# A change to a kernel

A Trainium2 kernel in Tile. Each change is traced through the code before it is run; then its result is given, and at the end why.

## The inputs

From the reference program:

~~~python
D_MODEL = 1024
BATCH = 1
SEQ = 256
DEPTH = 2
CHUNK = 128
N_SGU_GROUPS = 8
SGU_WIDTH = D_MODEL
SGU_GROUP = SGU_WIDTH // N_SGU_GROUPS
DIFF_HEAD_DIM = 64
N_DIFF_HEADS = D_MODEL // (2 * DIFF_HEAD_DIM)
DIFF_QK_WIDTH = N_DIFF_HEADS * 2 * DIFF_HEAD_DIM
DIFF_V_WIDTH = N_DIFF_HEADS * 2 * DIFF_HEAD_DIM
Q_BLOCK = 128
ROPE_THETA = 10000.0
N_BRANCH = 2
IN_WIDTH = 2 * SGU_WIDTH + 2 * DIFF_QK_WIDTH + DIFF_V_WIDTH + N_BRANCH * D_MODEL
SPLITS = [SGU_WIDTH, 2 * SGU_WIDTH, 2 * SGU_WIDTH + DIFF_QK_WIDTH,
          2 * SGU_WIDTH + 2 * DIFF_QK_WIDTH,
          2 * SGU_WIDTH + 2 * DIFF_QK_WIDTH + DIFF_V_WIDTH]
D_FF = 2816
ALPHA = (2.0 * DEPTH) ** 0.25
BETA = (8.0 * DEPTH) ** -0.25
LN_EPS = 1e-5
kernel_name = "hybrid_sgu_diffattn_macaron_deepnorm"
_drawn_inputs = setup_inputs
def setup_inputs(seed: int = 0) -> dict:
    key = jax.random.key(seed)
    ks = jax.random.split(key, 20)
    f32 = jnp.float32
    nrm = lambda k, shape, s: jax.random.normal(k, shape, f32) * s
    x = jax.random.normal(ks[0], (BATCH, SEQ, D_MODEL), f32)
    w_in = nrm(ks[1], (DEPTH, D_MODEL, IN_WIDTH), D_MODEL ** -0.5)
    gate_b = nrm(ks[2], (DEPTH, N_BRANCH, D_MODEL), 0.02)
    sgu_ln_g = 1.0 + nrm(ks[3], (DEPTH, SGU_WIDTH), 0.02)
    sgu_ln_b = nrm(ks[4], (DEPTH, SGU_WIDTH), 0.02)
    sgu_w = nrm(ks[5], (DEPTH, N_SGU_GROUPS, CHUNK, CHUNK), CHUNK ** -0.5)
    sgu_b = 1.0 + nrm(ks[6], (DEPTH, N_SGU_GROUPS, CHUNK), 0.02)
    lam = nrm(ks[7], (DEPTH, 4, DIFF_HEAD_DIM), 0.1)
    diff_ln_g = 1.0 + nrm(ks[8], (DEPTH, 2 * DIFF_HEAD_DIM), 0.02)
    w_branch = jnp.concatenate([
        nrm(ks[9], (DEPTH, 1, SGU_WIDTH, D_MODEL), BETA * SGU_WIDTH ** -0.5),
        nrm(ks[10], (DEPTH, 1, DIFF_V_WIDTH, D_MODEL), BETA * DIFF_V_WIDTH ** -0.5)], axis=1)
    w_out = nrm(ks[11], (DEPTH, D_MODEL, D_MODEL), BETA * D_MODEL ** -0.5)
    ffn_w1 = nrm(ks[12], (DEPTH, 2, D_MODEL, D_FF), D_MODEL ** -0.5)
    ffn_w3 = nrm(ks[13], (DEPTH, 2, D_MODEL, D_FF), D_MODEL ** -0.5)
    ffn_w2 = nrm(ks[14], (DEPTH, 2, D_FF, D_MODEL), BETA * D_FF ** -0.5)
    ln_g = 1.0 + nrm(ks[15], (DEPTH, 3, D_MODEL), 0.02)
    ln_b = nrm(ks[16], (DEPTH, 3, D_MODEL), 0.02)
    return {"x": x, "w_in": w_in, "gate_b": gate_b, "sgu_ln_g": sgu_ln_g,
            "sgu_ln_b": sgu_ln_b, "sgu_w": sgu_w, "sgu_b": sgu_b, "lam": lam,
            "diff_ln_g": diff_ln_g, "w_branch": w_branch, "w_out": w_out,
            "ffn_w1": ffn_w1, "ffn_w3": ffn_w3, "ffn_w2": ffn_w2,
            "ln_g": ln_g, "ln_b": ln_b}
def setup_inputs(seed=0):
    import zlib
    import numpy as np
    out = dict(_drawn_inputs(seed))
    spreads = {}
    factors = {'gate_b': 8.0,
     'sgu_ln_g': 161.768,
     'sgu_ln_b': 161.522,
     'sgu_b': 96.049,
     'lam': 3.78,
     'diff_ln_g': 33.259}
    for name, (base, spread) in spreads.items():
        noise = np.random.default_rng([zlib.crc32(name.encode()), seed]).standard_normal(out[name].shape)
        drawn = base * np.exp(spread * noise) if base else spread * noise
        out[name] = __import__('jax').numpy.asarray(drawn.astype(out[name].dtype))
    for name, factor in factors.items():
        out[name] = (out[name] * factor).astype(out[name].dtype)
    return out
~~~

## The kernel

This version passes the check below.

~~~python
import math
from contextlib import ExitStack, contextmanager, nullcontext
import numpy as np
import concourse.bass as bass
import concourse.tile as tile
from concourse import mybir
from concourse._compat import with_exitstack
from concourse.masks import make_causal_mask, make_identity
F32 = mybir.dt.float32
F32R = mybir.dt.float32r
BF16 = mybir.dt.bfloat16
I32 = mybir.dt.int32
U16 = mybir.dt.uint16
AF = mybir.ActivationFunctionType
ALU = mybir.AluOpType
AX = mybir.AxisListType
P = 128
D = 1024
T = 256
NT = T // P
KT = D // P
DEPTH = 2
DFF = 2816
FT = DFF // P
NB = 5
FB = 4 * NB
FA = FB - 4
HEADS = 8
HD = 64
GROUPS = 8
ALPHA = (2.0 * DEPTH) ** 0.25
EPS = 1e-5
CH = 2048
HC = CH // 2
NEG = -1e30
TAIL = 8
ROPE_THETA = 10000.0
STEP = 1000
WARM = 37
BIG = 3e38
RAW, HL = 4, 8
RSQRT_START = -554050368.0
def lambda_init(layer):
    return 0.8 - 0.6 * math.exp(-0.3 * layer)
@with_exitstack
def trunk(ctx, tc, x, xT, w13a, w13b, w2, wb, wqk, wu, wg, wgr, wbr, wbrr, wo, gateb, gatebr, sgug, sgub, sguwT, sgubias, lam, diffg,
          lng, lnb, lngT, lnbT, cosT, sinT, out):
    nc = tc.nc
    V, A, G, PE = nc.vector, nc.scalar, nc.gpsimd, nc.tensor
    ctx.enter_context(tc.manual_schedule(engines={mybir.EngineType.PE}))
    const = ctx.enter_context(tc.tile_pool(name="const", bufs=1))
    raw_pool = ctx.enter_context(tc.tile_pool(name="raw", bufs=RAW))
    hi_pool = ctx.enter_context(tc.tile_pool(name="hi", bufs=HL))
    lo_pool = ctx.enter_context(tc.tile_pool(name="lo", bufs=HL))
    xs = ctx.enter_context(tc.tile_pool(name="xs", bufs=2))
    act = ctx.enter_context(tc.tile_pool(name="act", bufs=26))
    res = ctx.enter_context(tc.tile_pool(name="res", bufs=2))
    tmp = ctx.enter_context(tc.tile_pool(name="tmp", bufs=2))
    small = ctx.enter_context(tc.tile_pool(name="small", bufs=3))
    psum = ctx.enter_context(tc.tile_pool(name="psum", bufs=4, space=bass.MemoryType.PSUM))
    serial = [0]
    def name(s):
        serial[0] += 1
        return f"{s}_{serial[0]}"
    def bank():
        return psum.tile([P, 512], F32, tag="main", name=name("bank"))
    def side_bank():
        return psum.tile([P, 512], F32, tag="side", name=name("sbank"))
    def slots(s, n, dtype=F32):
        return [act.tile([P, 512], dtype, tag="slot", name=name(s)) for _ in range((n + 1) // 2)]
    def view(tiles, per=2):
        return lambda k: tiles[k // per][:, (k % per) * T : (k % per + 1) * T]
    def both(k):
        return x_cat[k // 4][:, k % 4]
    def parts(f):
        return (lambda k: f(k)[:, :T]), (lambda k: f(k)[:, T:])
    def t512(s, n=3):
        return tmp.tile([P, 512], F32, tag="main", name=name(s), bufs=n)
    def s512(s, n=4):
        return tmp.tile([P, 512], F32, tag="side", name=name(s), bufs=n)
    def sm(s, n, dtype=F32, bufs=2):
        return small.tile([P, n], dtype, tag=f"{s}{n}", name=name(s), bufs=bufs)
    chunk = [0]
    def step():
        chunk[0] += 1
        tc.cur_priority = chunk[0] * STEP
    tc.cur_priority = 0
    @contextmanager
    def soon():
        was = tc.cur_priority
        tc.cur_priority = max(0, was - 2 * STEP)
        yield
        tc.cur_priority = was
    clock = [0.0]
    tasks = []
    def beat(w):
        clock[0] += w
        for task in list(tasks):
            if task[0] <= clock[0]:
                turn(task)
    def turn(task):
        try:
            task[0] = clock[0] + next(task[1])
        except StopIteration:
            tasks.remove(task)
    def beside(task, delay):
        tasks.append([clock[0] + delay, task])
    def finish_tasks():
        while tasks:
            for task in list(tasks):
                turn(task)
    gate, behind_norm, sooner = [], [None], []
    latest, added, emptied, silu, turned_by, loaded, spread = [None, None], [None], [None], [None], [None], [None], [None]
    def behind(ins):
        return tc.issue_after(ins) if ins is not None else nullcontext()
    def stream(src, width=CH, sub=HC, lent=(), after=(None, None), pool=()):
        step()
        raw = raw_pool.tile([P, CH], F32, tag="raw", name=name("raw"))
        for g in gate:
            g[0] -= 1
        while len(gate) > 1 and gate[1][0] < 0:
            gate.pop(0)
        with behind(gate[0][1] if gate and gate[0][0] < 0 else None):
            loaded[0] = nc.sync.dma_start(raw[:, :width], src).ins
        out = []
        first = sooner.pop() if sooner else latest
        for o in range(0, width, HC):
            eng = G if o // HC in pool else V
            if o // HC in lent:
                hi, lo = ([act.tile([P, 512], F32R, tag="slot", name=name(n)) for _ in range(2)] for n in ("lhi", "llo"))
                at = [(hi[j], lo[j]) for j in range(2)]
            else:
                hi = hi_pool.tile([P, HC], F32R, tag="hi", name=name("whi"))
                lo = lo_pool.tile([P, HC], F32R, tag="lo", name=name("wlo"))
                at = [(hi[:, p : p + sub], lo[:, p : p + sub]) for p in range(0, HC, sub)]
            for p, (h, w) in zip(range(0, HC, sub), at):
                r = raw[:, o + p : o + p + sub]
                with behind(first[0]):
                    A.activation(h, r, AF.Copy)
                with behind(after[o // HC] or (first[1] if eng is V else None)):
                    eng.tensor_tensor(out=w, in0=r, in1=h.bitcast(F32), op=ALU.subtract)
            out.append((hi, lo))
        return out
    def planes(v):
        return v.bitcast(U16).rearrange("p (w c) -> p w c", w=2)
    def numbers(v):
        return v.bitcast(U16).rearrange("p (c w) -> p w c", w=2)
    def parted(src, out):
        for w in range(2):
            G.tensor_copy(out=planes(out)[:, w], in_=numbers(src)[:, w])
    def moved(src, out):
        return nc.sync.dma_start(out.bitcast(U16).rearrange("p (k t) -> p k t", t=P), src.bitcast(U16),
                                 transpose=True).ins
    def joined(src, out, eng):
        for w in range(2):
            eng.tensor_copy(out=numbers(out)[:, w], in_=planes(src)[:, w])
    def transposed(src, out, via, lead, first, second, eng):
        if lead:
            yield lead
        with behind(behind_norm[0] if lead else None):
            parted(src, out)
        yield first
        with behind(loaded[0]):
            moved(out, via)
        yield second
        joined(via, out, eng)
    def split(hi, lo, src, eng=V, after=(None, None)):
        with behind(after[0]):
            a = A.activation(hi, src, AF.Copy).ins
        with behind(after[1]):
            return a, eng.tensor_tensor(out=lo, in0=src, in1=hi.bitcast(F32), op=ALU.subtract).ins
    def rsqrt(v, eps):
        ve, y = sm("ve", 1), sm("yi", 1, I32)
        V.tensor_scalar(out=ve, in0=v, scalar1=eps, scalar2=None, op0=ALU.add)
        V.tensor_scalar(out=y, in0=ve.bitcast(I32), scalar1=-0.5, scalar2=RSQRT_START, op0=ALU.mult, op1=ALU.add)
        y = y.bitcast(F32)
        for e in (-26 / 27, -8 / 9, -2 / 3):
            a, z = sm("nwa", 1), sm("nwy", 1)
            V.tensor_scalar(out=a, in0=y, scalar1=y, scalar2=ve, op0=ALU.mult, op1=ALU.mult)
            V.tensor_scalar(out=z, in0=a, scalar1=3.0 * 2.0 ** e, scalar2=y, op0=ALU.subtract, op1=ALU.mult)
            y = z
        return y
    def rsqrt4(v, scale):
        ve, y = sm("ve", 4), sm("yi", 4, I32)
        G.tensor_scalar(out=ve, in0=v, scalar1=scale, scalar2=None, op0=ALU.mult)
        G.tensor_scalar(out=y, in0=ve.bitcast(I32), scalar1=-0.5, scalar2=RSQRT_START, op0=ALU.mult, op1=ALU.add)
        y = y.bitcast(F32)
        for e in (-26 / 27, -8 / 9, -2 / 3):
            a, z = sm("nwa", 4), sm("nwy", 4)
            G.tensor_tensor(out=a, in0=y, in1=y, op=ALU.mult)
            G.tensor_tensor(out=a, in0=a, in1=ve, op=ALU.mult)
            G.tensor_scalar(out=a, in0=a, scalar1=3.0 * 2.0 ** e, scalar2=None, op0=ALU.subtract)
            G.tensor_tensor(out=z, in0=a, in1=y, op=ALU.mult)
            y = z
        return y
    def three(ps, xh, xl, w_hi, w_lo, start, stop):
        for n, (w, xx) in enumerate([(w_hi, xh), (w_lo, xh), (w_hi, xl)]):
            PE.matmul(ps, xx, w, start=start and n == 0, stop=stop and n == 2)
    def gemm_a2(srcs, xc, zs, rs=lambda: s512("r"), scale=1.0):
        b, got = [], []
        for src in srcs:
            got += stream(src)
            for hi, _ in got[-2:]:
                b.append(bank())
                for k in range(KT):
                    PE.matmul(b[-1], hi[:, k * P : (k + 1) * P], xc(k), start=k == 0, stop=False)
                beat(0.65)
        for n, (_, lo) in enumerate(got):
            s = slice(n % 2 * T, (n % 2 + 1) * T)
            if n % 2 == 0:
                r, z = rs(), zs(n // 2)
            for k in range(KT):
                PE.matmul(b[n][:, :T], lo[:, k * P : (k + 1) * P], xc(k)[:, :T], start=False, stop=k == KT - 1)
            emptied[0] = A.activation(r[:, s], b[n][:, T:], AF.Copy, scale=scale).ins
            if scale == 1.0:
                a = V.tensor_tensor(out=z[:, s], in0=b[n][:, :T], in1=r[:, s], op=ALU.add)
            else:
                a = V.scalar_tensor_tensor(out=z[:, s], in0=b[n][:, :T], scalar=scale, in1=r[:, s], op0=ALU.mult,
                                           op1=ALU.add)
            added[0] = a.ins
            beat(0.35)
            if n % 2:
                yield n // 2, z
    def rows_b(ps, t, k0, piece, xh, xl, kts, c0=0, n=512, first=0):
        hi, lo = piece
        for j in range(2):
            k, o = k0 + j, j * 512 + c0
            wh, wl = (w[j][:, c0 : c0 + n] if isinstance(w, list) else w[:, o : o + n] for w in (hi, lo))
            three(ps[:, :n], xh(k)[:, t * P : (t + 1) * P], xl(k)[:, t * P : (t + 1) * P], wh, wl,
                  k == first, k == (first - 1) % kts)
        beat(n / 1024)
    def gemm_b(src, kts, xh, xl, done, tail=4, last=()):
        blocks = [[(bank(), c, n) for c, n in (last if t else ()) or ((0, 512),)] for t in range(NT)]
        held = []
        for c in range(0, kts, 4):
            nk = min(4, kts - c)
            for i, piece in enumerate(stream(src[:, c * 512 : (c + nk) * 512], nk * 512)):
                k = c + 2 * i
                if k >= kts - tail:
                    held.append((k, piece))
                    continue
                for t in range(NT):
                    for ps, o, n in blocks[t]:
                        rows_b(ps, t, k, piece, xh, xl, kts, o, n)
        for t in range(NT):
            for ps, o, n in blocks[t]:
                for k, piece in held:
                    rows_b(ps, t, k, piece, xh, xl, kts, o, n)
                done(t, ps[:, :n], o, n)
    def gemm_b2(srcs, xh, xl, done, norm=None, second=(0, 1), each=None):
        lent, after = [()] * 4, [(None, None)] * 4
        if norm:
            lent = [(0, 1), (0,), (), ()]
            after[1:3] = (None, None if norm.front == 1 else norm.ends[0]), [norm.ends[0]] * 2
        ps = [[bank() for _ in range(2)] for _ in range(NT)]
        got = [[None] * 4 for _ in range(2)]
        for t in range(NT):
            order = second if t else (0, 1)
            for c in order:
                if norm:
                    norm.ready(t, c)
                    after[3] = [norm.ends[1]] * 2
                for m in range(2):
                    n = 2 * c + m
                    if t == 0:
                        got[m][2 * c : 2 * c + 2] = stream(srcs[m][:, c * CH : (c + 1) * CH], sub=512, lent=lent[n],
                                                           after=after[n], pool=(1,) if norm and norm.front == 1 and n == 1 else ())
                    for i in range(2 * c, 2 * c + 2):
                        rows_b(ps[t][m], t, 2 * i, got[m][i], xh, xl, KT, first=order[0] * KT // 2)
                    if each and c == order[1]:
                        each(t, m, ps[t][m])
            with behind(latest[0] if t == 0 else None):
                done(t, ps[t])
    def gemm_first(srcs, done):
        step()
        ps = [[bank() for _ in range(2)] for _ in range(NT)]
        raw = [[raw_pool.tile([P, CH], F32, tag="raw", name=name("raw")) for _ in range(2)] for _ in range(2)]
        for k0, nk in ((0, 1), (1, 1), (2, 1), (3, 1), (4, 2), (6, 2)):
            xr = slots("xraw", 2)[0][:, : nk * T]
            nc.sync.dma_start(xr, xT[:, k0 * T : (k0 + nk) * T])
            c, k = k0 // 4, k0 % 4
            if nk == 2 or k % 2 == 0:
                w = [[p.tile([P, HC], F32R, tag=n, name=name("w" + n)) for p, n in ((hi_pool, "hi"), (lo_pool, "lo"))]
                     for _ in range(2)]
            for m in range(2):
                (A if k0 + m == 0 else nc.sync).dma_start(raw[c][m][:, k * 512 : (k + nk) * 512],
                                                          srcs[m][:, k0 * 512 : (k0 + nk) * 512])
            x = x_cat[c][:, k : k + nk]
            split(x[:, :, :T], x[:, :, T:], xr.rearrange("p (k t) -> p k t", k=nk))
            ws = [[[v[:, (k + j) % 2 * 512 : (k + j) % 2 * 512 + 512] for v in w[m]] for m in range(2)]
                  for j in range(nk)]
            for j in range(nk):
                for m in range(2):
                    split(*ws[j][m], raw[c][m][:, (k + j) * 512 : (k + j + 1) * 512])
            end = k0 + nk == KT
            for ts in ((0,), (1,)) if end else ((0, 1),):
                for j in range(nk):
                    for m in range(2):
                        hi, lo = ws[j][m]
                        for y, o in ((hi, 0), (hi, T), (lo, 0)):
                            for t in ts:
                                PE.matmul(ps[t][m], x[:, j, o + t * P : o + (t + 1) * P], y,
                                          start=k0 + j == 0 and o == 0 and y is hi,
                                          stop=k0 + j == KT - 1 and y is lo)
                        beat(0.25 * len(ts))
                if end:
                    done(ts[0], ps[ts[0]])
    warm = const.tile([P, P], BF16, name="warm")
    V.memset(warm, 0.0)
    A.activation(sm("first", 1), warm[:, :1], AF.Silu)
    b = side_bank()
    for _ in range(WARM):
        PE.matmul(b[:, :P], warm, warm, start=True, stop=True)
    x_cat = [xs.tile([P, 4, 512], F32R, tag="x", name=name("x")) for _ in range(2)]
    ident = const.tile([P, P], F32, name="ident")
    make_identity(nc, ident)
    mask = const.tile([P, T], F32, name="mask")
    cos_t = const.tile([P, T], F32, name="cos_t")
    sin_t = const.tile([P, T], F32, name="sin_t")
    dgs = const.tile([P, DEPTH], F32, name="dgs")
    gbh = const.tile([P, DEPTH, 2, KT], F32, name="gbh")
    ln_g, ln_b = (const.tile([P, DEPTH, 3, KT], F32, name=n) for n in ("ln_g", "ln_b"))
    neg_lam = []
    x_tok = [res.tile([P, D], F32, tag="y", name=name("xtok")) for _ in range(NT)]
    def setup(after):
        G.memset(mask[:, :P], 0.0)
        make_causal_mask(nc, mask[:, P:], NEG)
        lam_t = s512("lam").rearrange("p (l f d) -> p l f d", l=DEPTH, f=4)
        for dst, src in ((x_tok[0], x[:P, :]), (x_tok[1], x[P:, :]), (cos_t, cosT), (sin_t, sinT), (dgs, diffg),
                         (gbh, gateb), (ln_g, lngT), (ln_b, lnbT), (lam_t, lam.partition_broadcast(P))):
            first = dst
            while len(first.shape) > 2:
                first = first[:, 0]
            V.tensor_copy(first[:, :1], after)
            G.dma_start(dst, src)
        yield 12
        with behind(added[0]):
            V.tensor_scalar(out=gbh, in0=gbh, scalar1=0.5, scalar2=None, op0=ALU.mult)
        pr = s512("lampr").rearrange("p (l f d) -> p l f d", l=DEPTH, f=4)[:, :, :2]
        for j in range(2):
            with behind(added[0]):
                V.tensor_tensor(out=pr[:, :, j], in0=lam_t[:, :, 2 * j], in1=lam_t[:, :, 2 * j + 1], op=ALU.mult)
        ls = const.tile([P, DEPTH, 2], F32, name="ls")
        V.tensor_reduce(out=ls, in_=pr, op=ALU.add, axis=AX.X)
        A.activation(ls, ls, AF.Exp)
        for l in range(DEPTH):
            nl = const.tile([P, 1], F32, name=f"neg_lam{l}")
            V.tensor_scalar(out=nl, in0=ls[:, l, 1:2], scalar1=ls[:, l, 0:1], scalar2=-lambda_init(l),
                            op0=ALU.subtract, op1=ALU.add)
            neg_lam.append(nl)
            with behind(added[0]):
                V.tensor_scalar(out=dgs[:, l : l + 1], in0=dgs[:, l : l + 1], scalar1=1.0 - lambda_init(l),
                                scalar2=None, op0=ALU.mult)
    def bc_load(src, after):
        t = res.tile([P, D], F32, tag="bc", name=name("bc"), bufs=2)
        V.tensor_copy(t[:, :1], after)
        spread[0] = G.dma_start(t, src.partition_broadcast(P)).ins
        return t
    class Norm:
        def __init__(self, l, i, scale, eps, after, last=False):
            self.scale, self.eps, self.last, self.done, self.front = scale, eps, last, set(), i
            self.ends, self.xhi, self.xlo = [None] * NT, {}, {}
            self.gT, self.bT = (v[:, l, i] for v in (ln_g, ln_b))
            self.y = x_tok
            self.group = 256 if last else 512
            self.st = [sm("st", D // self.group * 6, bufs=2) for _ in range(NT)]
            self.g, self.b = bc_load(lng[l, i], after), bc_load(lnb[l, i], after)
            if last:
                A.activation(self.g, self.g, AF.Copy, scale=-0.5)
                self.minus = s512("minus")
                A.activation(self.minus[:, :P], ident, AF.Copy, scale=-1.0)
                self.eps_t = self.minus[:, 2 * P : 2 * P + 1]
                V.memset(self.eps_t, eps)
                with behind(silu[0]):
                    A.activation(sm("first", 1), mask[:, :1], AF.Sqrt)
            else:
                self.via = []
                self.x = [xs.tile([P, 4, 512], F32R, tag="x", name=name("x")) for _ in range(2)]
        def part(self, t, c, ps):
            s = slice(c, c + ps.shape[1])
            with behind(self.xlo.get((0, 0)) if c else None):
                V.scalar_tensor_tensor(out=self.y[t][:, s], in0=self.y[t][:, s], scalar=self.scale, in1=ps,
                                       op0=ALU.mult, op1=ALU.add)
            for o in range(s.start, s.stop, self.group):
                g = o // self.group * 6
                V.bn_stats(out=self.st[t][:, g : g + 6], in_=self.y[t][:, o : o + self.group])
            if self.last and t == NT - 1 and s.stop < D:
                V.tensor_tensor(out=self.y[t][:, s], in0=self.y[t][:, s], in1=self.g[:, s], op=ALU.mult)
        def finish(self, t, waits):
            y = self.y[t]
            mv = sm("mv", 2)
            V.bn_aggr(out=mv, in_=self.st[t])
            if not self.last:
                r = rsqrt(mv[:, 1:2], self.eps)
                halves = slice(0, 512), slice(512, D)
                if t:
                    self.via += [t512("nvia") for _ in halves]
                for h in (0, 1) if t else (1, 0):
                    s = halves[h]
                    with behind(self.ends[t]):
                        self.ends[t] = V.tensor_scalar(out=y[:, s], in0=y[:, s], scalar1=mv[:, 0:1], scalar2=r,
                                                       op0=ALU.subtract, op1=ALU.mult).ins
                    if t:
                        self.ends[t] = self.plane(V, t, h, 1)
                if t == 0:
                    self.via.append(s512("nvia"))
                    for w in range(2):
                        self.ends[t] = self.plane(V, 0, 1, w)
                    beside(self.turned(waits), 0)
                else:
                    beside(self.sent(), 1.2)
                    beside(self.tokens(1), 10.8)
                return
            cuts = [slice(*c) for c in ((768, D), (512, 768), (0, 512))]
            ve, sd, r, a = (sm(n, 1) for n in ("ve", "nwy", "nwa", "nwy"))
            G.tensor_scalar(out=ve, in0=mv[:, 1:2], scalar1=self.eps, scalar2=None, op0=ALU.add)
            A.activation(sd, mv[:, 1:2], AF.Sqrt, bias=self.eps_t)
            rows = [y[:, s] for s in cuts]
            if t == NT - 1:
                rows[1:] = [side_bank()[:, : s.stop - s.start] for s in cuts[1:]]
                for b, s in zip(rows[1:], cuts[1:]):
                    PE.matmul(b, ident, y[:, s], start=True, stop=False)
                diag = self.minus[:, P : 2 * P]
                A.activation(diag, self.minus[:, :P], AF.Copy, scale=mv[:, 0:1])
                for b, s in zip(rows[1:], cuts[1:]):
                    PE.matmul(b, diag, self.g[:, s], start=False, stop=True)
            for s in cuts[: 1 if t == NT - 1 else 3]:
                V.scalar_tensor_tensor(out=y[:, s], in0=y[:, s], scalar=mv[:, 0:1], in1=self.g[:, s],
                                       op0=ALU.subtract, op1=ALU.mult)
            V.reciprocal(out=r, in_=sd)
            V.tensor_scalar(out=a, in0=r, scalar1=r, scalar2=ve, op0=ALU.mult, op1=ALU.mult)
            V.tensor_scalar(out=r, in0=a, scalar1=3.0, scalar2=r, op0=ALU.subtract, op1=ALU.mult)
            for n, (s, v) in enumerate(zip(cuts, rows)):
                V.scalar_tensor_tensor(out=y[:, s], in0=v, scalar=r, in1=self.b[:, s], op0=ALU.mult, op1=ALU.add)
                (nc.sync, A)[n % 2].dma_start(out[t * P : (t + 1) * P, s], y[:, s])
        def plane(self, eng, t, h, w):
            p, y = planes(self.via[2 * t + h - 1])[:, w], numbers(self.y[t][:, h * 512 : (h + 1) * 512])[:, w]
            return (A.activation(p, y, AF.Copy) if eng is A else eng.tensor_copy(out=p, in_=y)).ins
        def turned(self, wait):
            yield wait
            b = side_bank()
            for k in range(4):
                PE.transpose(b[:, k * P : (k + 1) * P], self.y[0][:, k * P : (k + 1) * P], ident)
            self.affine(0, 0, b, s512("xf"), (4,))
            yield 9
            yield from self.tokens(0)
        def tokens(self, t):
            with behind(added[0] if self.front else self.xlo[1, 1]):
                for v, op in ((self.g, ALU.mult), (self.b, ALU.add)):
                    V.tensor_tensor(out=self.y[t], in0=self.y[t], in1=v, op=op)
            yield 0
        def sent(self):
            two = [s512("ntwo")]
            with behind(loaded[0]):
                gate.append([3, moved(self.via[0], two[0])])
            yield 0.2
            self.affine(0, 1, self.via[0], self.via[0], (2, 2), two[0])
            with soon():
                for h in range(2):
                    self.plane(A, 1, h, 0)
            yield 0.4
            two += [s512("ntwo") for _ in range(2)]
            for h in range(2):
                last = moved(self.via[1 + h], two[1 + h])
            gate.append([2, last])
            yield 0.7
            self.affine(1, 0, self.via[1], self.via[1], (1, 1, 2), two[1])
            yield 1.7
            self.affine(1, 1, self.via[2], self.via[2], (2, 2), two[2])
        def affine(self, t, h, src, xf, pieces, two=None):
            self.done.add((t, h))
            k = 0
            with soon():
                for n in pieces:
                    if two is not None and k % 2 == 0:
                        for w in range(2):
                            i, o = planes(two)[:, w, k * P : (k + 2) * P], numbers(src)[:, w, k * P : (k + 2) * P]
                            if (t, h) == (1, 0):
                                V.tensor_copy(out=o, in_=i)
                            elif w:
                                behind_norm[0] = G.tensor_copy(out=o, in_=i).ins
                            else:
                                A.activation(o, i, AF.Copy)
                    for j in range(k, k + n):
                        s, f = slice(j * P, (j + 1) * P), slice(h * 4 + j, h * 4 + j + 1)
                        A.activation(xf[:, s], src[:, s], AF.Identity, scale=self.gT[:, f], bias=self.bT[:, f])
                    hi, lo = (self.x[h][:, k : k + n, o + t * P : o + (t + 1) * P] for o in (0, T))
                    last = split(hi, lo, xf[:, k * P : (k + n) * P].rearrange("p (k t) -> p k t", k=n),
                                 G if (t, h) == (0, 1) else V)
                    k += n
            self.xhi[t, h], self.xlo[t, h] = last
            if (t, h) == (1, 1):
                latest[:] = last
                sooner.append((self.xhi[0, 1], self.xlo[1, 0]))
        def ready(self, t, h):
            assert (t, h) in self.done, (t, h)
        def close(self):
            nonlocal x_cat
            if not self.last:
                x_cat = self.x
            return self
    def ffn(l, f, i, norm, last=False):
        xh, xl = parts(both)
        h_hi = [act.tile([P, 512], F32R, tag="slot", name=name("hhi")) for _ in range(FT // 2)]
        h_lo = [act.tile([P, 512], F32R, tag="slot", name=name("hlo")) for _ in range(FT // 2)]
        hh, hl = view(h_hi), view(h_lo)
        def front(n, wait):
            def done(t, ps):
                pool, tag = ((act, "val"), (res, "bc"))[n % 2]
                p = pool.tile([P, D], F32, tag=tag, name=name("planes"), bufs=2).rearrange("p (w c) -> p w c", w=2)
                s = p[:, 1]
                with behind(norm.xhi[1, 0] if norm and (n, t) == (0, 0) else None):
                    silu[0] = A.activation(s, ps[0], AF.Silu).ins
                added[0] = V.tensor_tensor(out=s, in0=s, in1=ps[1], op=ALU.mult).ins
                beside(turned(n, t, s, p, wait[t]), 0)
                if norm is None and (n, t) == (1, 0):
                    beside(setup(s[:, :1]), 0)
            return done
        def turned(n, t, s, p, wait):
            lead = 3.5 if n == 0 and norm else 0
            yield from transposed(s, p[:, 0], p[:, 1], lead, wait - lead, 0.6, G)
            x = p[:, 0].rearrange("p (k t) -> p k t", k=4)
            yield 0.6
            for j in range(2):
                k = (n * 4 if n < NB - 1 else FT - 4) // 2 + j
                hi, lo = (v[k].rearrange("p (k t) -> p k t", k=2)[:, :, t * P : (t + 1) * P] for v in (h_hi, h_lo))
                f = x[:, 2 * j : 2 * j + 2]
                with behind(silu[0]):
                    A.activation(hi, f, AF.Copy)
                with behind(added[0]):
                    V.tensor_tensor(out=lo, in0=f, in1=hi.bitcast(F32), op=ALU.subtract)
        for n in range(NB):
            srcs = [w13b[l, f, m * NB + n] for m in range(2)]
            if n == 0 and norm is None:
                gemm_first(srcs, front(n, (10.3, 10.3)))
            else:
                gemm_b2(srcs, xh, xl, front(n, (13.3, 10.3)), norm=norm if n == 0 else None)
        for j in range(FA, FT - 4, 2):
            for m, z in gemm_a2([w13a[l, f, j - FA + m] for m in range(2)], both, lambda m: t512("silu")):
                s = z[:, :T]
                silu[0] = A.activation(s, s, AF.Silu).ins
                V.tensor_tensor(out=s, in0=s, in1=z[:, T:], op=ALU.mult)
                split(hh(j + m), hl(j + m), s)
        ln = Norm(l, i, 2.0 * ALPHA, 4.0 * EPS, s[:, :1], last)
        gemm_b(w2[l, f, 0], FT, hh, hl, lambda t, p, c, n: ln.part(t, 0, p))
        def done(t, p, c, n):
            ln.part(t, 512 + c, p)
            if c + n == 512:
                ln.finish(t, 1.9)
        gemm_b(w2[l, f, 1], FT, hh, hl, done, tail=14, last=((0, 256), (256, 256)) if last else ())
        return ln.close()
    def mixer(l, i, norm):
        xh, xl = parts(both)
        V_, VAL_ = 0, 1
        val = [act.tile([P, 2, 512], F32, tag="val", name=name("val"), bufs=2) for _ in range(NT)]
        def got_val(t, ps):
            for h in range(2):
                with behind(norm.xhi[1, 0]):
                    A.activation(val[t][:, h], ps[h], AF.Copy)
        gemm_b2([wb[l, VAL_, 0], wb[l, VAL_, 1]], xh, xl, got_val, norm=norm)
        hb = slots("hb", 2 * KT, F32R)
        def rope(src, scale):
            (_, z), = gemm_a2([src], both, lambda m: slots("z", 2)[0], lambda: t512("r"), scale)
            sw, r = t512("swap"), slots("qk", 2)[0]
            for h in range(2):
                nc.sync.dma_start(sw[h::2, :], z[1 - h :: 2, :])
            r3, z3, s3 = (v.rearrange("p (j t) -> p j t", j=2) for v in (r, z, sw))
            c, s = (v.unsqueeze(1).to_broadcast([P, 2, T]) for v in (cos_t, sin_t))
            V.tensor_tensor(out=r3, in0=z3, in1=c, op=ALU.mult)
            turned_by[0] = G.tensor_tensor(out=s3, in0=s3, in1=s, op=ALU.mult).ins
            def rest():
                with behind(added[0]):
                    V.tensor_tensor(out=r, in0=r, in1=sw, op=ALU.add)
                yield 0
            beside(rest(), 1.55)
            return r
        def attend(hp, qT, kT):
            mx, sums = sm("mx", 8), sm("sums", 8)
            c4 = sm("c", 4)
            rc = sm("rc", 4)
            def rows(z, m, j, o, n):
                return z[m * HD : (m + 1) * HD, j * T + o : j * T + o + n]
            def scores(t):
                nk = (t + 1) * P
                banks = [side_bank() for _ in range(2)]
                for j in range(2):
                    for m in range(2):
                        PE.matmul(banks[m][:, j * nk : (j + 1) * nk], rows(qT, m, j, t * P, P), rows(kT, m, j, 0, nk),
                                  start=True, stop=True)
                return banks
            def exps(t, banks):
                nk = (t + 1) * P
                pp = []
                for m in range(2):
                    o = m * 4 + t * 2
                    p = s512("pp", 4)[:, : 2 * nk]
                    for j in range(2):
                        s, a = slice(j * nk, (j + 1) * nk), slice(o + j, o + j + 1)
                        V.tensor_tensor_reduce(out=p[:, s], in0=banks[m][:, s], in1=mask[:, T - nk :], scale=-1.0,
                                               scalar=BIG, op0=ALU.add, op1=ALU.min, accum_out=mx[:, a])
                        A.activation(p[:, s], p[:, s], AF.Exp, bias=mx[:, a], scale=-1.0, accum_out=sums[:, a])
                    pp.append(p)
                return pp
            def less(t, pp, out):
                nk = (t + 1) * P
                for j in range(2):
                    s = slice(j * nk, (j + 1) * nk)
                    V.scalar_tensor_tensor(out=out[:, s], in0=pp[1][:, s], scalar=c4[:, t * 2 + j : t * 2 + j + 1],
                                            in1=pp[0][:, s], op0=ALU.mult, op1=ALU.add)
                return out
            banks = [scores(t) for t in (1, 0)]
            second, first = exps(1, banks[0]), exps(0, banks[1])
            yield 1.2
            with behind(added[0]):
                V.reciprocal(out=rc, in_=sums[:, 4:])
            V.scalar_tensor_tensor(out=c4, in0=rc, scalar=neg_lam[l], in1=sums[:, :4], op0=ALU.mult, op1=ALU.mult)
            d1, d0, aT1 = (slots(n, 2)[0] for n in ("d", "d", "aT"))
            d0, aT0 = d0[:, :T], d0[:, T:]
            less(1, second, d1)
            less(0, first, d0)
            yield 1.7
            with behind(turned_by[0]):
                for d, a in ((d1, aT1), (d0, aT0)):
                    parted(d, a)
            yield 2
            for d, a in ((d1, aT1), (d0, aT0)):
                moved(a, d)
            yield 3.6
            with behind(emptied[0]):
                for d, a in ((d1, aT1), (d0, aT0)):
                    for w in range(2):
                        A.activation(numbers(a)[:, w], planes(d)[:, w], AF.Copy)
            yield 2 if hp else 1.5
            b = side_bank()
            for j in range(2):
                h = hp * 2 + j
                v = [val[c][:, h // 4, (h % 4) * P : (h % 4 + 1) * P] for c in range(2)]
                PE.matmul(b[:, j * P : (j + 1) * P], aT0[:, j * P : (j + 1) * P], v[0], start=True, stop=True)
                for c in range(2):
                    PE.matmul(b[:, T + j * P : T + (j + 1) * P], aT1[:, (j * 2 + c) * P : (j * 2 + c + 1) * P],
                               v[c], start=c == 0, stop=c == 1)
            on = slots("on", 2)[0]
            A.activation(on, b, AF.Copy)
            ss, s2 = sm("ss", 4), sm("s2", 4)
            A.activation(s2, sums[:, :4], AF.Square, scale=(2 * HD * EPS) ** 0.5)
            for q in range(4):
                s = slice(q * P, (q + 1) * P)
                A.activation(d1[:, s], on[:, s], AF.Square, accum_out=ss[:, q : q + 1])
            yield 0.8
            with behind(turned_by[0]):
                G.tensor_tensor(out=ss, in0=s2, in1=ss, op=ALU.add)
            r = rsqrt4(ss, 1.0 / (2 * HD))
            yield 3.6 if hp < 3 else 2.6
            for q in range(4):
                s = slice(q * P, (q + 1) * P)
                with behind(emptied[0]):
                    A.activation(on[:, s], on[:, s], AF.Copy, scale=r[:, q : q + 1])
            yield 0.4
            onT = slots("onT", 2)[0]
            parted(on, onT)
            yield 3.4 if hp < 2 else 1.4
            moved(onT, on)
            yield 1.8
            with behind(added[0]):
                joined(on, onT, V)
            yield 0.3
            dl = dgs[:, l : l + 1]
            for j in range(2):
                hi, lo = (hb[hp * 2 + j][:, o : o + T].rearrange("p (t c) -> p t c", t=NT) for o in (0, T))
                f = onT.rearrange("p (t j c) -> p j t c", t=NT, j=2)[:, j]
                with behind(emptied[0]):
                    A.activation(hi, f, AF.Copy, scale=dl)
                with behind(added[0]):
                    V.scalar_tensor_tensor(out=lo, in0=f, scalar=dl, in1=hi.bitcast(F32), op0=ALU.mult,
                                            op1=ALU.subtract)
        for hp in range(HEADS // 2):
            qT = rope(wqk[l, hp, 0], HD ** -0.5)
            kT = rope(wqk[l, hp, 1], 1.0)
            beside(attend(hp, qT, kT), 4.5 + 2.1 * hp)
            if hp == 1:
                gbias = bc_load(gatebr[l], qT[:, :1])
        gates, grow = [], []
        def gate_rows(br):
            gr = [slots("gr", 2)[0] for _ in range(NT)]
            grow.append(gr)
            def done(t, ps, c, n):
                added[0] = V.tensor_tensor(out=gr[t], in0=ps, in1=gbias[:, br * 512 : (br + 1) * 512], op=ALU.add).ins
                emptied[0] = A.activation(gr[t], gr[t], AF.Tanh, scale=0.5).ins
            gemm_b(wgr[l, br, 0], KT, xh, xl, done, tail=TAIL)
        def gate_columns(br):
            gt = slots("gate", KT // 2)
            gates.append(gt)
            for c in range(KT // 4):
                (_, b), = gemm_a2([wg[l, br, c]], both, lambda m: t512("gz"), lambda: t512("r"))
                for n in range(2):
                    s, k = slice(n * T, (n + 1) * T), KT // 2 + c * 2 + n
                    A.activation(gt[c][:, s], b[:, s], AF.Tanh, scale=0.5, bias=gbh[:, l, br, k : k + 1])
        for br in range(2):
            gate_rows(br)
            gate_columns(br)
        g_bc, b_bc = (bc_load(v[l], gates[0][0][:, :1]) for v in (sgug, sgub))
        us = []
        def u_part(gps):
            for gp in gps:
                uu = slots("u", 2)[0]
                us.append(uu)
                (_, uu), = gemm_a2([wu[l, gp]], both, lambda m: uu)
                A.activation(uu, uu, AF.Gelu)
        u_part((0, 1))
        vg = [act.tile([P, 2, 512], F32, tag="val", name=name("vg"), bufs=2) for _ in range(NT)]
        vst = [sm("vst", 12, bufs=2) for _ in range(NT)]
        for h in range(2):
            def got_v(t, ps, c, n):
                A.activation(vg[t][:, h], ps, AF.Gelu)
                V.bn_stats(out=vst[t][:, h * 6 : h * 6 + 6], in_=vg[t][:, h])
            gemm_b(wb[l, V_, h], KT, xh, xl, got_v)
        def settle():
            for t in range(NT):
                mv = sm("mv", 2)
                V.bn_aggr(out=mv, in_=vst[t])
                r = rsqrt(mv[:, 1:2], EPS)
                for h in range(2):
                    s = slice(h * 512, h * 512 + 512)
                    V.scalar_tensor_tensor(out=vg[t][:, h], in0=vg[t][:, h], scalar=mv[:, 0:1], in1=g_bc[:, s],
                                            op0=ALU.subtract, op1=ALU.mult)
                    V.scalar_tensor_tensor(out=vg[t][:, h], in0=vg[t][:, h], scalar=r, in1=b_bc[:, s],
                                            op0=ALU.mult, op1=ALU.add)
                    yield 1
        wsT, bsb = slots("wsT", 4), slots("bsb", 4)
        for h in range(2):
            s = slice(h * 512, h * 512 + 512)
            with behind(spread[0]):
                G.dma_start(wsT[h], sguwT[l][:, s])
            G.affine_select(out=wsT[h], in_=wsT[h], compare_op=ALU.is_ge, fill=0.0, base=0,
                            pattern=[[0, GROUPS // 2], [1, P]], channel_multiplier=-1)
            G.dma_start(bsb[h], sgubias[l][s].partition_broadcast(P))
        ha = slots("ha", 2 * KT, F32R)
        def spatial(gp):
            b = side_bank()
            for j in range(2):
                g = gp * 2 + j
                s = slice((g % 4) * P, (g % 4 + 1) * P)
                for t in range(NT):
                    PE.matmul(b[:, j * T + t * P : j * T + (t + 1) * P], vg[t][:, g // 4, s], wsT[g // 4][:, s],
                               start=True, stop=True)
            s1 = s512("sgu", 4)
            bias = bsb[gp // 2][:, (gp % 2) * T : (gp % 2 + 1) * T].rearrange("p (j t) -> p j t", j=2)
            for t in range(NT):
                V.tensor_tensor(out=s1.rearrange("p (j n t) -> p j n t", j=2, n=2)[:, :, t],
                                 in0=b.rearrange("p (j n t) -> p j n t", j=2, n=2)[:, :, t], in1=bias, op=ALU.add)
            V.tensor_tensor(out=s1, in0=s1, in1=us[gp], op=ALU.mult)
            for j in range(2):
                h = ha[gp * 2 + j]
                split(h[:, :T], h[:, T:], s1[:, j * T : (j + 1) * T])
            yield 0
        beside(settle(), 2.6)
        for gp in range(GROUPS // 2):
            beside(spatial(gp), 7.4 + 1.1 * gp)
        u_part((2, 3))
        m_hi, m_lo, turned_rows = [], [], [None, None]
        def branch_rows(br, h):
            def done(t, ps, c, n):
                g = grow[br][t]
                a = V.scalar_tensor_tensor(out=g, in0=g, scalar=1.0, in1=ps, op0=ALU.add, op1=ALU.mult)
                if br == 0:
                    a = V.tensor_tensor(out=g, in0=g, in1=grow[1][t], op=ALU.add)
                    beside(turned(t, g, grow[1][t]), 0)
                added[0] = a.ins
            gemm_b(wbrr[l, br, 0], KT, lambda k: h[k][:, :T], lambda k: h[k][:, T:], done, tail=8)
        def turned(t, g, p):
            if t == 0:
                parted(g, p)
            else:
                A.activation(planes(p)[:, 0], numbers(g)[:, 0], AF.Copy)
                G.tensor_copy(out=planes(p)[:, 1], in_=numbers(g)[:, 1])
            yield (3, 4.6)[t]
            with behind(loaded[0]):
                moved(p, g)
            joined(g, p, G)
            if t:
                yield 0.9
            for j in range(2):
                hi, lo = (v[j].rearrange("p (k t) -> p k t", k=2)[:, :, t * P : (t + 1) * P] for v in (m_hi, m_lo))
                f = p.rearrange("p (k t) -> p k t", k=4)[:, 2 * j : 2 * j + 2]
                with behind((settled[0] if t else emptied[0])):
                    a = A.activation(hi, f, AF.Copy)
                with behind((settled[1] if t else added[0])):
                    v = V.tensor_tensor(out=lo, in0=f, in1=hi.bitcast(F32), op=ALU.subtract)
            turned_rows[:] = a.ins, v.ins
        def branch_columns(br, h, groups):
            for cs in groups:
                for n, b in gemm_a2([wbr[l, br, c] for c in cs], lambda k: h[k], lambda m: t512("bz")):
                    g = gates[br][cs[n]]
                    V.scalar_tensor_tensor(out=g, in0=g, scalar=1.0, in1=b, op0=ALU.add, op1=ALU.mult)
                    yield cs[n], g
        branch_rows(1, hb)
        for _ in branch_columns(1, hb, ((0, 1),)):
            pass
        m_hi += slots("mhi", KT, F32R)
        m_lo += slots("mlo", KT, F32R)
        branch_rows(0, ha)
        for c, m in branch_columns(0, ha, ((0,), (1,))):
            V.tensor_tensor(out=m, in0=m, in1=gates[1][c], op=ALU.add)
            settled = split(m_hi[KT // 4 + c], m_lo[KT // 4 + c], m, after=turned_rows)
        ln = Norm(l, i, 2.0 * ALPHA, 4.0 * EPS, m[:, :1])
        gemm_b2([wo[l, 0], wo[l, 1]], view(m_hi), view(m_lo), lambda t, ps: ln.finish(t, 1.9), second=(1, 0),
                each=lambda t, h, ps: ln.part(t, h * 512, ps))
        return ln.close()
    norm = None
    for l in range(DEPTH):
        norm = ffn(l, 0, 0, norm)
        norm = mixer(l, 1, norm)
        norm = ffn(l, 1, 2, norm, last=l == DEPTH - 1)
_INS = ["x", "xT", "w13a", "w13b", "w2", "wb", "wqk", "wu", "wg", "wgr", "wbr", "wbrr", "wo", "gateb", "gatebr", "sgug",
        "sgub", "sguwT", "sgubias", "lam", "diffg", "lng", "lnb", "lngT", "lnbT", "cosT", "sinT"]
def _layout(i):
    c = np.ascontiguousarray
    L = DEPTH
    f = {k: np.asarray(v) for k, v in i.items()}
    x = f["x"].reshape(T, D)
    o = {"x": x, "xT": c(x.reshape(T, KT, P).transpose(2, 1, 0)).reshape(P, KT * T)}
    def cols(w):
        k, n = w.shape[-2:]
        w = w.reshape(*w.shape[:-2], k // P, P, n // P, P)
        a = w.ndim
        return w.transpose(*range(a - 4), a - 2, a - 3, a - 4, a - 1)
    def pairs(w):
        w = cols(w)
        lead = w.shape[:-4]
        n = w.shape[-4]
        w = w.reshape(*lead, n // 2, 2, P, KT, P)
        a = w.ndim
        return c(w.transpose(*range(a - 4), a - 3, a - 4, a - 2, a - 1)).reshape(*lead, n // 2, P, CH)
    def halves(w):
        k, n = w.shape[-2:]
        w = w.reshape(*w.shape[:-2], k // P, P, n // 512, 512)
        a = w.ndim
        w = c(w.transpose(*range(a - 4), a - 2, a - 3, a - 4, a - 1))
        return w.reshape(*w.shape[:-2], (k // P) * 512)
    w13 = f["ffn_w1"], f["ffn_w3"]
    a, b = FA * P, (FT - 4) * P
    o["w13a"] = c(np.stack([cols(w[..., a:b]) for w in w13], axis=4)).reshape(L, 2, FT - FB, P, CH)
    o["w13b"] = c(np.concatenate([halves(np.concatenate([w[..., :a], w[..., b:]], axis=-1)) for w in w13], axis=2))
    o["w2"] = halves(f["ffn_w2"])
    u, v, q, k, val, ga, gb = (f["w_in"][:, :, s * D : (s + 1) * D] for s in range(7))
    o["wb"] = np.stack([halves(w) for w in (v, val)], axis=1)
    q, k = (w.reshape(L, D, -1, 2, HD // 2).swapaxes(-1, -2).reshape(w.shape) for w in (q, k))
    o["wqk"] = np.stack([pairs(w) for w in (q, k)], axis=2)
    o["wu"] = pairs(u)
    o["wg"] = np.stack([pairs(w[..., 512:]) for w in (ga, gb)], axis=1)
    o["wgr"] = np.stack([halves(w[..., :512]) for w in (ga, gb)], axis=1)
    o["wbr"] = pairs(f["w_branch"][..., 512:])
    o["wbrr"] = halves(f["w_branch"][..., :512])
    o["gatebr"] = c(f["gate_b"].reshape(L, 2, D)[..., :512]).reshape(L, D)
    o["wo"] = halves(f["w_out"])
    o["gateb"] = c(f["gate_b"].reshape(L, 2, KT, P).transpose(3, 0, 1, 2))
    o["sgug"], o["sgub"] = f["sgu_ln_g"], f["sgu_ln_b"]
    o["sguwT"] = c(f["sgu_w"].transpose(0, 3, 1, 2)).reshape(L, P, GROUPS * P)
    o["sgubias"] = f["sgu_b"].reshape(L, GROUPS * P)
    o["lam"] = f["lam"]
    o["diffg"] = c(f["diff_ln_g"].T)
    o["lng"], o["lnb"] = f["ln_g"], f["ln_b"]
    for k in ("lng", "lnb"):
        o[k + "T"] = c(o[k].reshape(L, 3, KT, P).transpose(3, 0, 1, 2))
    inv = np.float32(ROPE_THETA) ** (-np.arange(0, HD, 2, dtype=np.float32) / np.float32(HD))
    ang = np.arange(T, dtype=np.float32)[:, None] * inv.astype(np.float32)[None, :]
    cs = np.cos(ang.astype(np.float64)).astype(np.float32).T
    sn = np.sin(ang.astype(np.float64)).astype(np.float32).T
    for k, a, b in (("cosT", cs, cs), ("sinT", -sn, sn)):
        o[k] = c(np.tile(np.stack([a, b], axis=1).reshape(HD, T), (2, 1)))
    return o
def kernel(**inputs):
    import concourse.bacc as bacc
    from concourse.bass_utils import run_bass_kernel_spmd
    arrays = _layout(inputs)
    nc = bacc.Bacc("TRN2", target_bir_lowering=False, num_devices=1)
    feed, args = {}, []
    for n in _INS:
        a = np.ascontiguousarray(arrays[n])
        feed[f"in_{n}"] = a
        args.append(nc.dram_tensor(f"in_{n}", a.shape, mybir.dt.from_np(a.dtype), kind="ExternalInput").ap())
    out = nc.dram_tensor("out_x", (T, D), F32, kind="ExternalOutput").ap()
    with tile.TileContext(nc) as tc:
        trunk(tc, *args, out)
    r = run_bass_kernel_spmd(nc, [feed], core_ids=[0])
    return r.results[0]["out_x"].reshape(1, T, D)
~~~

## The check

Each version is built for the chip and then run in the instruction-level simulator with its race detector on. The run must end, and the outputs must be finite and agree with the reference within bounds. A version can fail by a data race, a semaphore race, a deadlock, NaN or inf, wrong values, a read of memory that it has not written, or a refusal by the build. The simulator fills memory that was never written with NaN and refuses most reads of bytes that still belong to an earlier tile. Tile gives a tile its slot at its first write; tiles of one tag take their slots in the order in which the code first writes them, while other ready work may be reordered; a deadlock over slots is found when the kernel is built. The race detector takes semaphore waits and drains, with what follows from them, as order. Queue order serves between TensorE's matmuls and transposes, except in the row-tile case below; on another engine it does not order a compute instruction's write after an earlier compute instruction's read, whatever the distance. It also counts as data races, when nothing orders them, two engines on one PSUM bank and 32-partition quadrant, reads included; two matmuls from different row tiles of one tiling mode into one bank and quadrant; and two Pool instructions in which different Q7 cores both read or both write the same 16 partitions, the cores being counted from each operand's start partition. A wait on an engine's compute instruction covers its earlier compute instructions. Most reads of SBUF or PSUM bytes last written under another tensor's name are refused, padding included.

## Change 1, to the kernel above

~~~diff
--- before.py
+++ after.py
@@ -271,6 +271,26 @@
                         each(t, m, ps[t][m])
             with behind(latest[0] if t == 0 else None):
                 done(t, ps[t])
+    def gemm_two(srcs, xh, xl, done):
+        order = [(t, m) for t in range(NT) for m in range(2)]
+        ps = [[side_bank() for _ in range(2)] for _ in range(NT)]
+        got = [[None] * 4 for _ in range(2)]
+        for k in range(KT):
+            if k % 4 == 0:
+                for m in range(2):
+                    got[m][k // 2 : k // 2 + 2] = stream(srcs[m][:, k // 4 * CH : (k // 4 + 1) * CH], sub=512)
+            for p in range(4):
+                for n in range(3):
+                    for half in range(2):
+                        t, m = order[(p + 2 * half) % 4]
+                        hi, lo = (w[half * 64 : half * 64 + 64, k % 2 * 512 : k % 2 * 512 + 512] for w in got[m][k // 2])
+                        y, x = ((hi, xh), (lo, xh), (hi, xl))[n]
+                        PE.matmul(ps[t][m], x(k)[half * 64 : half * 64 + 64, t * P : (t + 1) * P], y,
+                                  start=k == 0 and n == 0 and p < 2, stop=k == KT - 1 and n == 2 and p > 1,
+                                  skip_group_check=True)
+                beat(0.25)
+        for t in range(NT):
+            done(t, ps[t])
     def gemm_first(srcs, done):
         step()
         ps = [[bank() for _ in range(2)] for _ in range(NT)]
@@ -533,6 +553,8 @@
             srcs = [w13b[l, f, m * NB + n] for m in range(2)]
             if n == 0 and norm is None:
                 gemm_first(srcs, front(n, (10.3, 10.3)))
+            elif n == 2:
+                gemm_two(srcs, xh, xl, front(n, (9.3, 10.3)))
             else:
                 gemm_b2(srcs, xh, xl, front(n, (13.3, 10.3)), norm=norm if n == 0 else None)
         for j in range(FA, FT - 4, 2):
~~~

### Trace

1. The hunks.
- Hunk 1 adds `gemm_two`: four PSUM tiles of tag "side", four `stream` calls (tags "raw", "hi", "lo"), and matmuls with K=64 operands from partitions 0-63 and 64-127, alternating, into `ps[t][m]`.
- Hunk 2 sends `n == 2` of every `ffn` to `gemm_two`, with `front(2, (9.3, 10.3))`; the first wait falls from 13.3 to 9.3.

2. Shapes and indices. `srcs[m]` is `w13b[l, f, m*5+2]`, 4096 columns. At k=0 columns 0:2048 are streamed, at k=4 columns 2048:4096. Each `stream` returns two `(hi, lo)` pairs of [128, 1024], assigned to `got[m][0:2]` and `got[m][2:4]`. Piece k//2 holds K-tiles k and k+1 at offsets 0 and 512: k=0 piece 0 offset 0, k=5 piece 2 offset 512, k=7 piece 3 offset 512. This matches `halves`, where K-tile k sits at k*512. `lent=()`, so `hi` is a tile and can be sliced. `x(k)` is [128, 256]; the slice is [64, 128] stationary, the moving operand [64, 512], both starting at partition 0 or 64, output [128, 512] fp32, exactly one bank. Both operands share a start partition, so the row tile is defined.

3. Who writes the bytes first? `hi` and `lo` are written in full by `A.activation` and `tensor_tensor` in `stream`, for both 512-wide parts, before k reads them. `x_cat` was completed before n=0. No unwritten read arises here.

4. Bank sequence. `order` = b0 (0,0), b1 (0,1), b2 (1,0), b3 (1,1). Index is `(p + 2*half) % 4`. Writing L for half 0 and H for half 1:
- p=0: b0L b2H, three times
- p=1: b1L b3H, three times
- p=2: b2L b0H, three times
- p=3: b3L b1H, three times

Each bank receives both halves of every k, with three products each, so the sum over K is complete.

5. Are the flags right? `start` holds for k=0, n=0, p<2: b0L, b2H, b1L, b3H, the first write to each of the four banks, once each. M=128 covers all four quadrants, so the whole bank's bits are cleared. `stop` holds for k=7, n=2, p>1: b2L, b0H, b3L, b1H, the last write of each. The arithmetic is sound if the matmuls are ordered.

6. Slots of "hi" and "lo" (8 each). `gemm_two` takes 2 streams × 2 at k=0 and again at k=4, 8 in total. The first four are last read at k=3; all earlier users belong to n=1's matmuls, which precede on TensorE. "raw" takes 4 of 4, each freed after its split. Nothing waits on a later matmul, so no cycle through these tags.

7. Slots of "side" in PSUM (4). All four are live until `done`. Other users ahead of n=2, outside the mixer, are `warm`'s bank and `Norm.turned`'s `side_bank()`, run 1.9 beats after `finish(0)`, with its readers in `affine(0, 0, ...)` traced at once. Those come during or before n=0, as `norm.ready(0, 0)` asserts. `front`'s `turned` uses DMA transposes and SBUF only. In the mixer the side banks of `attend` and `spatial` are read long before. The four slots are free at n=2, and `done` releases them: Silu reads `ps[0]`, the VectorE multiply reads `ps[1]`.

8. Clock. `beat(0.25)` × 4 × 8 = 8. `gemm_b2` gives `rows_b` calls of 0.5: 2 t × 2 c × 2 m × 2 i = 16 calls = 8. Totals agree. What differs is that both `done` calls come at the end of n=2, at clock C+8.

9. Does `done` meet a tile of n=0 still untraced? n=2 uses tag "val", 2 slots, as does n=0. n=0's t=1 task starts at C-8 (C is the start of n=2), waits 10.3 in total, then 0.6 and 0.6, and ends near C+3.5 plus rounding to beats. It is traced before C+8. n=2's tasks end at C+8+9.3+1.2 = C+18.5 and C+8+10.3+1.2 = C+19.5. n=4 starts at C+16 and allocates "val" at C+20 (t=0) and C+24 (t=1). With beats of 0.5 the t=0 task turns near C+17.5, C+18.5, C+19.5, before C+20; the t=1 task ends by about C+20.5, before C+24. The shortened wait covers this, and `h_hi`/`h_lo` for n=2 are written before the w2 GEMM.

10. Row tiles on one bank. Bank b0 is written by row tile L at p=0 (rows 0-63) and by row tile H at p=2 (rows 64-127); both outputs span partitions 0-127, so every quadrant is shared. Both matmuls are in the same 64-row tiling mode. The Trainium skill, page "PSUM — Partial Sum Buffer", states that different row tiles may not access one bank at the same time, that software has to synchronise them, and that such a pair raises the collision error.

11. What orders b0L (k=0, p=0, n=2) before b0H (k=0, p=2, n=0)? Between them stand b2H, six matmuls of p=1 and b2L: distance in the queue only. Tile gives two TensorE instructions queue order and no semaphore, also under `manual_schedule`. The check accepts queue order between TensorE instructions except across row tiles, so the distance counts for nothing.

12. Can a wait supply the order by way of another engine? It would need an instruction on another engine that waits on b0L or a later matmul, and b0H waiting on that instruction. b0H reads `got[0][0]`'s `hi` and `xh(0)`. That `hi` part was already waited for by b0L and b2H at p=0, since one activation writes all 128 partitions. p=1 waits on `got[1][0]`, whose writers wait on DMA and on slots released by n=1's matmuls, all earlier than b0L. The bank slots' release waits fall on the first writes at p=0 and p=1 and concern older users of those slots. At p=2 no new operand appears, so no new wait is emitted. The pair is unordered; indeed b2L, issued just before b0H, already meets b2H of p=0 in the same way.

13. Does `skip_group_check=True` alter this? By its name it lifts the check on accumulation groups; it adds no semaphore or drain to the loop. The passing kernel's row-tiled `scores` puts row tile m into `banks[m]`, one bank per row tile, which the new code does not do.

14. Later trips repeat the pattern: at k=1, p=0, b0L follows b0H of k=0, p=2; a wait on new weights there depends on no matmul of this GEMM. The same holds through k=7.

15. Weighing. Shapes, flags, slots and task timing close. A refusal at build is possible in principle, but the operands follow the tiling rules and no printed line points to one. The unordered writes from two row tiles into one bank and quadrant occur on every schedule, at k=0, p=2 of the first `ffn`'s n=2. The forecast is a data race reported as a PSUM bank conflict between TensorE row tiles.

Verdict before the run: it fails with a data race (chance of passing: 6 in 100).

### Result

The version failed with a data race.

~~~text
PsumBankConflict: PSUM bank conflict (core 0): PE WRITE(sbank_90_555) and the earlier PE WRITE(sbank_90_555) both use PSUM bank 1, partitions 0-31, and nothing orders them: the earlier instruction is PE instruction #272 and engine PE is only synchronized with PE instructions through #236. PSUM collision: two Tensor Engine matmuls from different row tiles (stationary operands at SBUF partitions 64 and 0, tiling mode 64x128) write the same PSUM bank quadrant (partitions 0-127 and 0-127) without ordering. The PE array runs different row tiles of one tiling mode concurrently; on trn2 this is NRT error 1004 (PSUM_COLLISION) at 4 or more fp32 columns per matmul and silently wrong sums at 1-2 columns.
Prior Instruction I-590 :  PE Matmult out=[dt.float32@sbank_90_555_set:[[512, 128], [1, 512]]] in=[dt.float32r@whi_93_559_set+65536:[[1024, 64], [1, 512]], dt.float32r@x_3_129_set+131456:[[2048, 64], [1, 128]]] start_tensor_calc=False stop_tensor_calc=False tile_size=(64, 128) tile_position=(64, 0) 
Current Instruction I-599 :  PE Matmult out=[dt.float32@sbank_90_555_set:[[512, 128], [1, 512]]] in=[dt.float32r@whi_93_559_set:[[1024, 64], [1, 512]], dt.float32r@x_3_129_set+128:[[2048, 64], [1, 128]]] start_tensor_calc=False stop_tensor_calc=False tile_size=(64, 128) tile_position=(0, 0) 
~~~

## Why change 1 failed

Another version passed the same check. Against the failing version (the hunks that bear on the fault; 2 others are left out):

~~~diff
--- before.py
+++ after.py
@@ -229,6 +229,34 @@
             three(ps[:, :n], xh(k)[:, t * P : (t + 1) * P], xl(k)[:, t * P : (t + 1) * P], wh, wl,
                   k == first, k == (first - 1) % kts)
         beat(n / 1024)
+    def rows_two(banks, t, k0, piece, xh, xl):
+        hi, lo = piece
+        for j in range(2):
+            k, s = k0 + j, slice(j * 512, (j + 1) * 512)
+            for n, (y, x) in enumerate(((hi, xh), (lo, xh), (hi, xl))):
+                for half in range(2):
+                    r = slice(half * P // 2, (half + 1) * P // 2)
+                    PE.matmul(banks[half], x(k)[r, t * P : (t + 1) * P], y[r, s], start=k == 0 and n == 0,
+                              stop=k == KT - 1 and n == 2)
+        beat(0.5)
+    def gemm_two(srcs, xh, xl, done):
+        got = [[None] * 4 for _ in range(2)]
+        for t in range(NT):
+            ps = [[(bank if t else side_bank)() for _ in range(2)] for _ in range(2)]
+            for c in range(2):
+                for m in range(2):
+                    if t == 0:
+                        got[m][2 * c : 2 * c + 2] = stream(srcs[m][:, c * CH : (c + 1) * CH], sub=512)
+                    for i in range(2 * c, 2 * c + 2):
+                        rows_two(ps[m], t, 2 * i, got[m][i], xh, xl)
+            whole = []
+            with behind(latest[0] if t == 0 else None):
+                for a, b in ps:
+                    v = s512("part")
+                    A.activation(v, b, AF.Copy)
+                    V.tensor_tensor(out=v, in0=a, in1=v, op=ALU.add)
+                    whole.append(v)
+            done(t, whole)
     def gemm_b(src, kts, xh, xl, done, tail=4, last=()):
         blocks = [[(bank(), c, n) for c, n in (last if t else ()) or ((0, 512),)] for t in range(NT)]
         held = []
@@ -271,26 +299,6 @@
                         each(t, m, ps[t][m])
             with behind(latest[0] if t == 0 else None):
                 done(t, ps[t])
-    def gemm_two(srcs, xh, xl, done):
-        order = [(t, m) for t in range(NT) for m in range(2)]
-        ps = [[side_bank() for _ in range(2)] for _ in range(NT)]
-        got = [[None] * 4 for _ in range(2)]
-        for k in range(KT):
-            if k % 4 == 0:
-                for m in range(2):
-                    got[m][k // 2 : k // 2 + 2] = stream(srcs[m][:, k // 4 * CH : (k // 4 + 1) * CH], sub=512)
-            for p in range(4):
-                for n in range(3):
-                    for half in range(2):
-                        t, m = order[(p + 2 * half) % 4]
-                        hi, lo = (w[half * 64 : half * 64 + 64, k % 2 * 512 : k % 2 * 512 + 512] for w in got[m][k // 2])
-                        y, x = ((hi, xh), (lo, xh), (hi, xl))[n]
-                        PE.matmul(ps[t][m], x(k)[half * 64 : half * 64 + 64, t * P : (t + 1) * P], y,
-                                  start=k == 0 and n == 0 and p < 2, stop=k == KT - 1 and n == 2 and p > 1,
-                                  skip_group_check=True)
-                beat(0.25)
-        for t in range(NT):
-            done(t, ps[t])
     def gemm_first(srcs, done):
         step()
         ps = [[bank() for _ in range(2)] for _ in range(NT)]
~~~

The message names one tile, `sbank_90_555`, written from `tile_position=(64, 0)` by I-590 and from `tile_position=(0, 0)` by I-599. With `order[(p + 2 * half) % 4]`, bank (1,0) takes half 1 at p=0 and half 0 at p=2. The current operand `x_3_129_set+128` is t=1. The prior reads `whi` with x at 131456 = 64 * 2048 + 384, the low part of t=1, so it is the n=2 write of p=0. No new operand appears at p=2, and the waits at p=1 depend on no matmul of this GEMM, so no wait orders the pair: PE is synchronized only through #236, the earlier write is #272.

The rule stands in the message and in the Trainium skill, page "PSUM — Partial Sum Buffer": different row tiles may not access one bank at once, and software must synchronise them. In the passing kernel `scores` was protected by `banks[m]`, one bank per row tile.

The repair deletes the rotating loop. `rows_two` writes `banks[half]`, so each row tile keeps its own bank for the whole accumulation, and `A.activation(v, b, AF.Copy)` with `V.tensor_tensor(out=v, in0=a, in1=v, op=ALU.add)` sums the halves in SBUF. That removes the shared bank and is a cure.

On a chip such a pair, when it overlaps, raises error 1004 at these 512 columns. Whether these two, six matmuls apart, would overlap is not run; nothing in the kernel orders them.

The trace in hindsight. Steps 10 to 12 decided it; step 12's closing clause names the reported pair, b2L at p=2 against b2H of p=0.

Step 3 is false in "`x_cat` was completed before n=0": in the first `ffn`, `gemm_first` writes it during n=0, and later norms also complete theirs during n=0. It is still complete before n=2, so the conclusion of step 3 stands.

Step 9 is half a beat early in its turns. A task added by `beside(..., 0)` first runs at the next beat, here C+8.5, so the t=0 task of n=2 turns at C+18, C+19 and C+20, and the t=1 task ends at C+21. The t=0 task still ends in the beat just before `done` allocates at C+20, so the conclusion of step 9 stands, with no beat to spare.

Step 13 rested on a guess from the name `skip_group_check`; the result settles that it does not hide the conflict and that the build accepts the 64-row operands. The version reached the simulator, so the build found no deadlock over the slots of steps 6, 7 and 9; the run itself stopped at the conflict.

To carry over. When a change splits K into operands from different partition ranges, list for each PSUM bank the row tiles that write it. Two row tiles of one tiling mode on one bank and quadrant need a wait or an explicit drain between them, or separate banks; rotating the banks only adds queue distance.
